# A change to a kernel

A Trainium2 kernel in raw Bass. Each change is traced through the code before it is run; then its result is given, and at the end why.

## The inputs

From the reference program:

~~~python
D_MODEL = 1024
BATCH = 1
SEQ = 512
DEPTH = 2
N_MIXERS = 2
N_SUBLAYERS = 3
ATTN_HEADS = 8
ATTN_HEAD_DIM = D_MODEL // (2 * ATTN_HEADS)
ATTN_V_DIM = 2 * ATTN_HEAD_DIM
Q_BLOCK = 128
NUM_BUCKETS = 32
MAX_DISTANCE = 128
HGRN_EXPAND = 128
HGRN_HEADS = D_MODEL // HGRN_EXPAND
HGRN_FORGET_DIM = HGRN_HEADS * HGRN_EXPAND
HGRN_HEAD_V = D_MODEL // HGRN_HEADS
HGRN_CHUNK = 64
D_FF = 2816
N_ATTN_LAYERS = (DEPTH + 1) // 2
N_HGRN_LAYERS = DEPTH // 2
EPS = 1e-6
DEPTH_2 = 1
GLA_HEADS = 4
GLA_DK = 48
GLA_DV = 96
GLA_GATE_RANK = 16
GLA_GATE_NORM = 16.0
GLA_CHUNK = 64
DSA_HEADS = 6
DSA_DH = 64
IDX_HEADS = 4
IDX_DIM = 32
TOPK_MAX = 256
QUERY_BLOCK = 128
POOL_GROUPS = 4
POOL_GC = 64
POOL_WINDOWS = (2, 4, 8, 16)
REL_BUCKETS = 32
REL_MAX_DIST = 128
GLA_W = GLA_HEADS * GLA_DV
DSA_W = DSA_HEADS * DSA_DH
POOL_W = POOL_GROUPS * POOL_GC
D_MIX = GLA_W + DSA_W + POOL_W
IN_COLS = sum(IN_SIZES)
_drawn_inputs = setup_inputs
def setup_inputs(seed=0):
    out = dict(first_inputs(seed))
    for name, value in second_inputs(seed + 1).items():
        if name != "x":
            out[name + "_2"] = value
    return out
def setup_inputs(seed=0):
    import zlib
    import numpy as np
    out = dict(_drawn_inputs(seed))
    spreads = {}
    factors = {'norm_g': 4.046,
     'attn_q_gain': 8.0,
     'attn_k_gain': 8.0,
     'attn_subln_gain': 8.0,
     'hgrn_out_gain': 25.08,
     'gla_gate_b_2': 18.137,
     'gla_norm_g_2': 22.685,
     'rel_bias_2': 64.0,
     'pool_scale_2': 18.654,
     'norm_g_2': 3.616,
     'gla_gate_w2_2': 3.954}
    for name, (base, spread) in spreads.items():
        noise = np.random.default_rng([zlib.crc32(name.encode()), seed]).standard_normal(out[name].shape)
        drawn = base * np.exp(spread * noise) if base else spread * noise
        out[name] = jnp.asarray(drawn.astype(out[name].dtype))
    for name, factor in factors.items():
        out[name] = (out[name] * factor).astype(out[name].dtype)
    return out
~~~

## The kernel

This version passes the check below. Parts that the changes do not touch are left out, as marked.

~~~python
from contextlib import ExitStack
import concourse.bass as bass
from concourse import mybir
P = 128
T = 512
D = 1024
KD = D // P
TT = T // P
FF = 2816
KF = FF // P
KH = KF // 2
SLOT = KH * P
# ... lines 13 to 16 left out
GH, GK, GV = 4, 48, 96
DH = 6
# ... lines 19 to 21 left out
TOEP = 4
# ... lines 23 to 61 left out
SECOND = second_blocks()
NATURAL = ("gv", "dv")
UP, DOWN = 2 * KF, 2 * KD
FIRST = {}
# ... lines 66 to 68 left out
    FIRST[_name] = _at
# ... lines 70 to 76 left out
class Line:
    def __init__(self, eng, own):
        self.eng, self.own, self.count, self.last, self.i, self.per = eng, own, {}, None, None, {}
    def __call__(self, ins, sem=None):
        sem = sem or self.own
        ins.then_inc(sem, 1)
        self.count[sem.name] = self.count.get(sem.name, 0) + 1
        self.last = sem
        return ins
    def value(self, sem):
        n = self.count.get(sem.name, 0)
        per = self.per.get(sem.name, 0)
        return self.i * per + n if self.i is not None and per else n
    def settle(self):
        if self.last is not None:
            self.eng.wait_ge(self.last, self.value(self.last))
    def loop(self, first, end, body, per):
        if end <= first:
            return
        self.settle()
        per = {s.name: k for s, k in per}
        start = dict(self.count)
        with self.eng.Fori(0, end - first) as i:
            self.i, self.per = i, per
            body(i)
            self.i, self.per = None, {}
        for name in set(self.count) | set(per):
            had = self.count.get(name, 0) - start.get(name, 0)
            assert had == per.get(name, 0), (name, had, per.get(name, 0))
            self.count[name] = start.get(name, 0) + (end - first) * had
def program(nc, x, c, ada_w, ada_b, norm_g, ffn_w_in, ffn_w_down, attn_w_qkv, attn_w_o, attn_q_gain,
# ... lines 108 to 111 left out
    with ctx:
        def sb(name, shape, dt=F32, where=ctx):
            return where.enter_context(nc.sbuf_tensor(name, shape, dt))
        def sem(name):
            return ctx.enter_context(nc.semaphore(name))
        xT = sb("xT", [P, KD, T])
        h_hi = sb("h_hi", [P, KD, T], F32R)
        h_lo = sb("h_lo", [P, KD, T], F32R)
        raw = sb("raw", [P, 4, SLOT])
        w_hi = sb("w_hi", [P, 2, SLOT], F32R)
        w_lo = sb("w_lo", [P, 2, SLOT], F32R)
        ada = sb("ada", [P, 4, D])
        ada_sum = sb("ada_sum", [P, D])
        ident = sb("ident", [P, P])
        ones = sb("ones", [P, P])
        halves = sb("halves", [P, P])
        rows = sb("rows", [P, 2, P])
        cols = sb("cols", [P, 2, P])
        mod = sb("mod", [P, 18 * KD])
# ... lines 131 to 136 stand in the diff
        rstd = sb("rstd", [P, T])
        lnt = sb("lnt", [P, T])
        tmp = sb("tmp", [P, 4, T])
        eight = sb("eight", [P, 3, 8])
        gend = sb("gend", [P, 2, 8])
        ph = ExitStack()
# ... lines 143 to 217 left out
        B = [ctx.enter_context(nc.psum_tensor(f"bank{i}", [P, T], F32)) for i in range(8)]
        bias_dram = nc.dram_tensor("bias_scratch", (2, 8, P, 640), F32)
        bias_line = nc.dram_tensor("bias_lines", (HEADS + DH, 640), F32)
        landed = [sem(f"landed{i}") for i in range(4)]
        first_landed = [sem(f"first_landed{i}") for i in range(16)]
        ada_landed = [sem(f"ada_landed{i}") for i in range(4)]
        hi_ready = sem("hi_ready")
# ... lines 225 to 230 stand in the diff
        ada_done = sem("ada_done")
        ada_turned = sem("ada_turned")
        ada_summed = sem("ada_summed")
        quads_ready = sem("quads_ready")
        setup = sem("setup")
# ... lines 236 to 249 left out
        x_ready = sem("x_ready")
        sq_ready = sem("sq_ready")
        sum_ready = sem("sum_ready")
        rms_ps = sem("rms_ps")
        rstd_ready = sem("rstd_ready")
        t_ready = sem("t_ready")
        hhi_ready = sem("hhi_ready")
        h_ready = sem("h_ready")
        silu_ready = sem("silu_ready")
        g_ready = sem("g_ready")
        gt_ready = sem("gt_ready")
# ... lines 261 to 357 left out
        def plus(i, per, base):
            return base if i is None else i * per + base
# ... lines 360 to 362 left out
        def landings(n):
            total = 0
            for m in range(n % 4, n + 1, 4):
                if m >= FIRST["OUT"]:
                    total += 2
                elif m >= FIRST["P2"]:
                    total += len(SECOND[m - FIRST["P2"]][2])
                else:
                    total += 1
            return 16 * total
# ... lines 373 to 393 left out
        def final_pe(pe):
            final_turn(pe, KD - 2)
            pe.wait_ge(sum_ready, (KD - 1) * 7)
# ... lines 397 to 399 left out
            last.then_inc(rms_ps, 1)
            pe.wait_ge(sq_ready, KD * 8)
# ... lines 402 to 404 left out
            last.then_inc(rms_ps, 1)
# ... lines 406 to 410 left out
        def final_act(act, line):
# ... lines 412 to 417 left out
            for t in (0, 2):
                for a, b in FIN:
                    line(nc.scalar.activation(out_rows[:, t, a * P:b * P], final_source(t, a, b), ACT.Copy,
                                              scale=token_rstd(t)), fin_even)
        def final_dve(dve, line):
            dve.wait_ge(rms_ps, 8)
            line(nc.vector.tensor_copy(small[:, 60:64], B[5][:, 0:TT]))
            dve.wait_ge(rms_ps, 9)
            line.settle()
            line(nc.vector.tensor_tensor(small[:, 60:64], small[:, 60:64], B[6][:, 0:TT], ALU.add), fin_sum)
            dve.wait_ge(rstd_ready, 8)
# ... lines 429 to 436 left out
        def load_ada(pool, q, kk, l, col, i=None):
            pool.wait_ge(ada_used, plus(i, 8, 8 * (q - 1) + kk - 3 if 8 * (q - 2) + kk >= 4 else 8))
# ... lines 439 to 479 left out
        NEXT = ("F0", "QKV", "F1", "F2", "HIN", "F3", "P2")
        HALVED = {FIRST[name] + 2: m for m, name in enumerate(NEXT)}
        HALF = KD * P // 2
        def first_half_hi(act, line, m):
            n = FIRST[NEXT[m]] + 2
            act.wait_ge(landed[n % 4], landings(n))
            act.wait_ge(half_used, m + 1)
            line(nc.scalar.activation(w_hi[:, n % 2, 0:HALF], raw[:, n % 4, 0:HALF], ACT.Copy), half_hi)
        def first_half_lo(dve, line, m):
            n = FIRST[NEXT[m]] + 2
# ... lines 490 to 495 stand in the diff
                x = 2 * IN_H[n]
                return tuple(half[:, x:x + 2, :].rearrange("p a n -> p (a n)")[:, a:b] for half in (h_hi, h_lo))
            return w_hi[:, n % 2, a:b], w_lo[:, n % 2, a:b]
        def weights_pe(pe, n, k, i=None):
            if n in HALVED and i is None:
                if k == 0:
                    pe.wait_ge(half_lo, HALVED[n] + 1)
                elif k == KD // 2:
                    pe.wait_ge(lo_ready, n + 1)
            elif k == 0:
                pe.wait_ge(lo_ready, plus(i, 4, n + 1))
        def split_hi(act, line, n, i=None):
            if n >= BLOCKS:
                return
            k = tiles_of(n)
            base = landings(n)
            if n in HALVED:
                act.wait_ge(used, n - 1)
                line(nc.scalar.activation(w_hi[:, n % 2, HALF:KD * P], raw[:, n % 4, HALF:KD * P], ACT.Copy), hi_ready)
                return
            act.wait_ge(landed[n % 4], plus(i, 16, base))
            if n in IN_H:
                act.wait_ge(used, FIRST["WO"])
            elif n - 2 in IN_H:
                act.wait_ge(used, n - 3)
            elif n >= 2:
                act.wait_ge(used, plus(i, 4, n - 1))
            if k == 9:
                line(nc.scalar.activation(w_hi[0:GV, n % 2, 0:GH * P], raw[0:GV, n % 4, 0:GH * P], ACT.Copy))
                line(nc.scalar.activation(w_hi[:, n % 2, GH * P:9 * P], raw[:, n % 4, GH * P:9 * P], ACT.Copy), hi_ready)
            else:
                line(nc.scalar.activation(w_place(n, 0, k * P)[0], raw[:, n % 4, 0:k * P], ACT.Copy), hi_ready)
        def split_lo(dve, line, n, i=None):
            if n >= BLOCKS:
                return
            k = tiles_of(n)
            dve.wait_ge(hi_ready, plus(i, 4, n + 1))
            if n in HALVED:
                line(nc.vector.tensor_tensor(w_lo[:, n % 2, HALF:KD * P], raw[:, n % 4, HALF:KD * P],
                                             w_hi[:, n % 2, HALF:KD * P].bitcast(F32), ALU.subtract), lo_ready)
                return
            if k == 9:
                line(nc.vector.tensor_tensor(w_lo[0:GV, n % 2, 0:GH * P], raw[0:GV, n % 4, 0:GH * P],
                                             w_hi[0:GV, n % 2, 0:GH * P].bitcast(F32), ALU.subtract))
                line(nc.vector.tensor_tensor(w_lo[:, n % 2, GH * P:9 * P], raw[:, n % 4, GH * P:9 * P],
                                             w_hi[:, n % 2, GH * P:9 * P].bitcast(F32), ALU.subtract), lo_ready)
            else:
                hi, lo = w_place(n, 0, k * P)
# ... lines 544 to 549 stand in the diff
            bank = back_bank(n, j)
            xj = xT[:, bass.ds(jj, 1), :].rearrange("p a n -> p (a n)") if i is not None else xT[:, j, :]
            gc = gate_col[:, bass.ds(jj, 1)] if i is not None else gate_col[:, j:j + 1]
            line(nc.vector.scalar_tensor_tensor(out=xj, in0=bank[:, :], scalar=gc, in1=xj,
# ... lines 554 to 559 stand in the diff
                return
            dve.wait_ge(sq_ready, line.value(x_ready))
            line(nc.vector.tensor_tensor(sumsq[:, :], sumsq[:, :], sq[:, :], ALU.add), sum_ready)
        def residual_act(act, line, n, count, j, i=None):
            jj = plus(i, 2, j)
            if j == KD - 1:
                nc.scalar.preload_act_table_set("natural_log_exp_and_others")
                split_hi(act, line, n + 2)
# ... lines 568 to 573 stand in the diff
                weights_pe(pe, n, k, i)
                if waits:
                    pe.wait_ge(waits[0], waits[1] + k)
                r = rows_of[k] if rows_of else P
                wh, wl = (w[0:r] for w in w_place(n, k * P, (k + 1) * P))
                end = k == len(xs) - 1
                nc.tensor.matmul(out_ap, wh, xh, start=(k == 0), stop=False)
                nc.tensor.matmul(out_ap, wh, xl, start=False, stop=False)
                last = nc.tensor.matmul(out_ap, wl, xh, start=False, stop=end)
            last.then_inc(used, 1)
        H_TILES = [(h_hi[:, k, :], h_lo[:, k, :]) for k in range(KD)]
        def product_pair(pe, m, banks):
            n = FIRST[NEXT[m]]
            pe.wait_ge(lo_ready, n + 2)
            for k, (xh, xl) in enumerate(H_TILES):
                pe.wait_ge(hhi_ready, KD * m + k + 1)
                for b in range(2):
                    s = (n + b) % 2
                    nc.tensor.matmul(banks[b][:, :], w_hi[:, s, k * P:(k + 1) * P], xh, start=(k == 0), stop=False)
                    nc.tensor.matmul(banks[b][:, :], w_lo[:, s, k * P:(k + 1) * P], xh, start=False, stop=False)
                pe.wait_ge(h_ready, KD * m + k + 1)
                for b in range(2):
                    s = (n + b) % 2
                    last = nc.tensor.matmul(banks[b][:, :], w_hi[:, s, k * P:(k + 1) * P], xl, start=False,
                                            stop=(k == KD - 1))
                    if k == KD - 1:
                        last.then_inc(used, 1)
                    elif k == KD // 2 - 1 and b == 0:
                        last.then_inc(half_used, 1)
        def product_part(pe, n, bank, part, waits=None):
            for k in range(4 * part, 4 * part + 4):
                weights_pe(pe, n, k)
                if waits:
                    pe.wait_ge(waits[0], waits[1] + k)
                xh, xl = H_TILES[k]
                wh, wl = w_hi[:, n % 2, k * P:(k + 1) * P], w_lo[:, n % 2, k * P:(k + 1) * P]
# ... lines 610 to 612 left out
            if part == 1:
                last.then_inc(used, 1)
        def product_rows(pe, n, bank, width=P, waits=None):
# ... lines 616 to 618 left out
            for t in range(TT):
                o = bank[:, t * width:(t + 1) * width]
                for k in range(KD):
                    xh, xl = h_hi[:, k, t * P:(t + 1) * P], h_lo[:, k, t * P:(t + 1) * P]
                    wh = w_hi[:, n % 2, k * P:k * P + width]
                    wl = w_lo[:, n % 2, k * P:k * P + width]
# ... lines 625 to 627 left out
            last.then_inc(used, 1)
# ... lines 629 to 631 left out
        def norm_pe(pe, m):
            pe.wait_ge(sum_ready, (KD - 1) * m)
            nc.tensor.matmul(B[5][:, :], ones[:, :], sumsq[:, :], start=True, stop=False)
            idle_turns(4)
            pe.wait_ge(sq_ready, KD * (m + 1))
            nc.tensor.matmul(B[5][:, :], ones[:, :], sq[:, :], start=False, stop=True).then_inc(rms_ps, 1)
            idle_turns(14)
        def first_norm_pe(pe):
            pe.wait_ge(diag_ready, TT)
            for t in range(TT):
                s = slice(t * P, (t + 1) * P)
                last = nc.tensor.matmul(B[5][:, s], ones[:, :], tmp[:, 2, s], start=True, stop=True)
            last.then_inc(rms_ps, 1)
        def norm_root_act(act, line, m):
            act.wait_ge(rms_ps, m + 1)
            line(nc.scalar.activation(lnt[:, :], B[5][:, :], ACT.Ln, bias=eps_c, scale=1.0 / D))
# ... lines 648 to 653 stand in the diff
                act.wait_ge(t_ready, KD * m + j + 1)
                shift = mod[:, 24 * m + j:24 * m + j + 1] if m < 6 else small[:, 7:8]
                line(nc.scalar.activation(h_hi[:, j, :], tmp[:, j % 4, :], ACT.Identity, bias=shift), hhi_ready)
                if j == 5:
                    first_half_hi(act, line, m)
# ... lines 659 to 664 stand in the diff
                    line(nc.vector.tensor_scalar(gate_col[:, :], mod[:, 24 * m + 16:24 * m + 24],
                                                 1.0 if m % 3 == 1 else 0.5, None, ALU.mult))
                line.settle()
                line(nc.vector.tensor_tensor(scale_col[:, :], scale_col[:, :], cols[:, 0, 8 * m:8 * m + 8], ALU.mult))
            else:
                line(nc.vector.tensor_copy(scale_col[:, :], cols[:, 0, 8 * m:8 * m + 8]))
                line(nc.vector.memset(gate_col[:, :], 1.0))
            dve.wait_ge(rms_ps, m + 1)
            line(nc.vector.memset(sumsq[:, :], 0.0))
            line.settle()
            dve.wait_ge(rstd_ready, m + 1)
            def lower(j):
                dve.wait_ge(hhi_ready, KD * m + j + 1)
                shift = mod[:, 24 * m + j:24 * m + j + 1] if m < 6 else small[:, 7:8]
                line(nc.vector.scalar_tensor_tensor(out=h_lo[:, j, :], in0=tmp[:, j % 4, :], scalar=shift,
                                                    in1=h_hi[:, j, :].bitcast(F32), op0=ALU.add,
                                                    op1=ALU.subtract), h_ready)
            for j in range(KD):
                if j >= 4:
                    dve.wait_ge(h_ready, KD * m + j - 3)
# ... lines 685 to 690 left out
            first_half_lo(dve, line, m)
        NORM_OF = {"F0": 0, "QKV": 1, "F1": 2, "F2": 3, "HIN": 4, "F3": 5, "P2": 6}
        RES_OF = {"F0": 1, "WO": 2, "F1": 3, "F2": 4, "HO": 5, "F3": 6, "OUT": 7}
        def ffn_pe(pe, name, fidx, q0, parts):
            n0 = FIRST[name]
            def up(n, i, m):
# ... lines 697 to 706 stand in the diff
            if parts:
                ada_quads_pe(pe, q0, parts)
            pe.wait_ge(g_ready, 1 + KF * (fidx + 1))
            xb = KD * RES_OF[name]
            with pe.Fori(0, KD // 2) as i:
                for s in range(2):
                    pe.wait_ge(x_ready, plus(i, 2, xb + s - 1))
                    bank = B[s][:, :]
                    for b in range(2):
                        n = n0 + UP + 2 * s + b
                        pe.wait_ge(lo_ready, plus(i, 4, n + 1))
                        for k in range(KH):
# ... lines 719 to 721 left out
                            wh, wl = w_hi[:, n % 2, k * P:(k + 1) * P], w_lo[:, n % 2, k * P:(k + 1) * P]
# ... lines 723 to 725 left out
                        last.then_inc(used, 1)
# ... lines 727 to 738 left out
        def ada_turn_dve(dve, line, q, i=None):
            dve.wait_ge(ada_used, plus(i, 8, 8 * q))
            for half in range(2):
                line(nc.vector.transpose(tmp[:, 2 + half, :], ada_sum[:, half * T:(half + 1) * T]), ada_turned)
        def ada_sums(dve, line, q, slot, i=None):
            for half in range(2):
                dve.wait_ge(ada_turned, plus(i, 2, 2 * (q - 2) + half + 1))
# ... lines 746 to 790 left out
        def ada_dve(dve, line, q, kk, i=None):
# ... lines 792 to 794 left out
            else:
                dve.wait_ge(ada_landed[kk % 4], plus(i, 32, 16 * (2 * (q - 2) + kk // 4 + 1)))
                tile = ada[:, kk % 4, :]
            if kk == 0:
                if q == 2:
                    dve.wait_ge(ada_done, 2)
                elif q > 2 and q != 9:
                    dve.wait_ge(ada_turned, plus(i, 2, 2 * (q - 2)))
                line(nc.vector.tensor_scalar(ada_sum[:, :], tile, cact[:, 0:1], None, ALU.mult), ada_used)
            else:
                dve.wait_ge(ada_used, plus(i, 8, 8 * (q - 1) + kk))
                line(nc.vector.scalar_tensor_tensor(out=ada_sum[:, :], in0=tile, scalar=cact[:, kk:kk + 1],
                                                    in1=ada_sum[:, :], op0=ALU.mult, op1=ALU.add), ada_used)
        def ada_take(dve, line):
            dve.wait_ge(ada_done, 2)
            line(nc.vector.tensor_tensor(mod[:, 0:16], B[4][:, 0:16], cols[:, 1, 0:16], ALU.add))
            line.settle()
# ... lines 812 to 826 stand in the diff
            up(n0, None, 0)
            k = 1
            line.loop(k, KF // 2 - 1, lambda i: up(n0 + 4 * k, i, k), ((hi_ready, 4), (silu_ready, 2), (ghi_ready, 2)))
            up(n0 + 4 * (KF // 2 - 1), None, KF // 2 - 1)
            xb = KD * RES_OF[name]
            def down(n, i, m):
                for s in range(2):
# ... lines 834 to 846 stand in the diff
                            ada_dve(dve, line, q0 + m - 1, kk, i)
                    if ada_end and s == 1:
                        ada_turn_dve(dve, line, q0 + m - 1, i)
                    if ada_begin and s == 1:
                        for kk in (0, 1):
# ... lines 852 to 863 stand in the diff
                        ada_dve(dve, line, q0 + m, 2, i)
                    dve.wait_ge(ghi_ready, plus(i, 2, f0 + 1))
                    f = bass.ds(plus(i, 2, 2 * m + s), 1)
                    line(nc.vector.tensor_tensor(g_lo[:, f, :].rearrange("p a n -> p (a n)"), tmp[:, s, :],
                                                 g_hi[:, f, :].rearrange("p a n -> p (a n)").bitcast(F32),
# ... lines 869 to 874 stand in the diff
            k = parts + 1
            line.loop(k, KF // 2 - 1, lambda i: up(n0 + 4 * k, i, k, False, False), per)
            up(n0 + 4 * (KF // 2 - 1), None, KF // 2 - 1, False, False)
            if parts:
                ada_quads_dve(dve, line, q0, parts)
            if n0 == 0:
                line(nc.vector.tensor_scalar(gate_col[:, :], mod[:, 16:24], 0.5, None, ALU.mult))
# ... lines 882 to 890 stand in the diff
            for j in range(skip, KD):
                if name == "WO" and j < 6:
                    pe.wait_ge(x_ready, xb + j - 3)
                elif j >= 2:
                    pe.wait_ge(x_ready, xb + j - 1)
                elif by_tile:
# ... lines 897 to 900 left out
                product(pe, FIRST[name] + j, back_bank(FIRST[name] + j, j)[:, :], xs, waits=(y_ready, ybase) if by_tile and j == 0 else None,
                        rows_of=rows_of)
        def back_act(act, line, name):
            for j in range(KD):
# ... lines 905 to 907 left out
                elif j or name != "OUT":
                    split_hi(act, line, FIRST[name] + j + 1)
                residual_act(act, line, FIRST[name] + j, KD * RES_OF[name] + j + 1, j)
                if name == "WO" and j < 2:
                    split_hi(act, line, FIRST[name] + j + 4)
# ... lines 913 to 919 stand in the diff
                elif j or name != "OUT":
                    split_lo(dve, line, FIRST[name] + j + 1)
                residual_dve(dve, line, FIRST[name] + j, j)
                if name == "WO" and j < 2:
                    split_lo(dve, line, FIRST[name] + j + 4)
# ... lines 925 to 983 left out
        def rows_dve(dve, line, base, heads, comps, extra):
            s_t = a_of(comps)
            n = heads * TT
            def maxima(u):
# ... lines 988 to 992 left out
                for cc in range(comps):
                    if comps == 2:
                        bias = toep1[:, h, T - w:T]
# ... lines 996 to 999 left out
                    else:
                        bias = toepr[:, h % TOEP, T - w:T]
# ... lines 1002 to 1040 left out
        def rows_act(act, line, base, pv_base, heads, comps, extra):
# ... lines 1042 to 1044 left out
            def late(u, first):
# ... lines 1046 to 1048 left out
            def step(u):
                if u < n:
# ... lines 1051 to 1053 left out
                    for cc in range(comps):
                        line(nc.scalar.activation(s_t[:, u % 3, cc, 0:w], s_t[:, u % 3, cc, 0:w], ACT.Exp,
                                                  bias=m_col(u, cc), accum_out=l_col(u, cc)),
# ... lines 1057 to 1088 left out
        def head_out_dve(dve, line, m, osb, gain, ors, y, gate=None, y1=None):
# ... lines 1090 to 1114 left out
        def attention_pe(pe):
            n0 = FIRST["QKV"]
            def sums(h):
# ... lines 1118 to 1120 left out
                nc.tensor.matmul(B[7][:, :], ones[:, :], osq1[:, :], start=True, stop=True).then_inc(o_ss, 1)
            def aux(b):
# ... lines 1123 to 1125 left out
                if b % 3 < 2:
                    nc.tensor.matmul(B[2][:, :], halves[:, :], sq[:, :], start=True, stop=True).then_inc(headss, 1)
# ... lines 1128 to 1161 left out
        def wo_part(pe, j, tiles):
            n = FIRST["WO"] + j
            for k in tiles:
                if k == 0:
                    pe.wait_ge(lo_ready, n + 1)
# ... lines 1167 to 1173 left out
                wh, wl = w_place(n, k * P, (k + 1) * P)
# ... lines 1175 to 1177 left out
                if k == KD - 1:
                    last.then_inc(used, 1)
        def attention_act(act, line):
# ... lines 1181 to 1194 left out
            def copy(b):
                h = b // 3
                act.wait_ge(used, n0 + b + 1)
# ... lines 1198 to 1206 left out
            step, late = rows_act(act, line, 0, 0, HEADS, 2,
# ... lines 1208 to 1270 left out
        def product_quarter(pe, n, bank, part, waits=None):
            for k in (2 * part, 2 * part + 1):
                weights_pe(pe, n, k)
                if waits:
                    pe.wait_ge(waits[0], waits[1] + k)
                xh, xl = H_TILES[k]
                wh, wl = w_hi[:, n % 2, k * P:(k + 1) * P], w_lo[:, n % 2, k * P:(k + 1) * P]
# ... lines 1278 to 1280 left out
            if part == 3:
                last.then_inc(used, 1)
        def hgrn_pe(pe):
# ... lines 1284 to 1311 left out
            def sums(h):
# ... lines 1313 to 1315 left out
                nc.tensor.matmul(B[7][:, :], ones[:, :], sq[:, :], start=True, stop=True).then_inc(o_ss, 1)
# ... lines 1317 to 1374 left out
        def hgrn_act(act, line):
            a = nc.scalar
            n0 = FIRST["HIN"]
            def gates(b, j):
                act.wait_ge(used, n0 + b + 1)
# ... lines 1380 to 1393 left out
            def query(b, j):
                act.wait_ge(used, n0 + b + 1)
# ... lines 1396 to 1398 left out
            def value(b, j):
                act.wait_ge(used, n0 + b + 1)
                if j:
                    act.wait_ge(vt_ps, j)
                line(a.activation(hvT[:, :], hgrn_bank(b)[:, :], ACT.Copy), v_copied)
# ... lines 1404 to 1425 left out
            def gate(b, j):
                act.wait_ge(used, n0 + b + 1)
# ... lines 1428 to 1608 left out
        Y_TILES = [0, 1, 2, 3, 7, 8, 4, 5, 6]
# ... lines 1610 to 1621 left out
        def y_act(act, line, m):
            y_made(act, m)
            if m == GH:
                act.wait_ge(used, FIRST["OUT"])
            r = GV if m < GH else P
            line(nc.scalar.activation(y_pair(Y_TILES[m])[0][0:r], y_source(m), ACT.Copy), y_hi)
        def y_dve(dve, line, m):
            dve.wait_ge(y_hi, M2 + m + 1)
            r = GV if m < GH else P
            hi, lo = y_pair(Y_TILES[m])
            line(nc.vector.tensor_tensor(lo[0:r], y_source(m), hi[0:r].bitcast(F32), ALU.subtract), y_ready)
        def out_part(pe, j, ms):
# ... lines 1634 to 1640 left out
            for m in ms:
# ... lines 1642 to 1645 left out
                hi, lo = y_pair(k)
                wh, wl = w_hi[0:r, n % 2, k * P:(k + 1) * P], w_lo[0:r, n % 2, k * P:(k + 1) * P]
# ... lines 1648 to 1724 left out
        def second_pe(pe):
# ... lines 1726 to 1818 left out
            def gla_sum(h):
# ... lines 1820 to 1823 left out
                t_.matmul(B[7][:, :], ones[0:GV, :], sq[0:GV, :], start=True, stop=True).then_inc(o_ss, 1)
# ... lines 1825 to 1885 left out
        def second_act(act, line):
            s_ = nc.scalar
            n0 = FIRST["P2"]
            def evict(b):
                kind, t, _ = SECOND[b]
                act.wait_ge(used, n0 + b + 1)
# ... lines 1892 to 1918 left out
            def relu(n):
# ... lines 1920 to 1923 left out
                line(s_.activation(work[:, 4 + n % 2, 0:(i + 1) * P], B[2 + n % 2][:, 0:(i + 1) * P], ACT.Relu,
                                   scale=32.0 ** -0.5), ix_r)
# ... lines 1926 to 1930 left out
            def decays(t):
# ... lines 1932 to 1938 left out
                for ch in range(8):
                    s = slice(64 * ch, 64 * ch + 64)
                    line(s_.activation(gE[:, 2, s], tmp[:, 2 + t, s], ACT.Exp, scale=1.0 / 16,
                                       bias=gend[:, t, ch:ch + 1]), gl_e if ch == 7 else None)
# ... lines 1943 to 1975 left out
            row_step, late = rows_act(act, line, U2, PV2 + GH, DH, 1, ((4, out_pair),))
# ... lines 1977 to 2020 left out
        def second_dve(dve, line):
# ... lines 2022 to 2134 left out
            for s in range(END):
# ... lines 2136 to 2155 left out
                if s == TOP_AT + 20:
                    dve.wait_ge(ix_k, line.value(ix_k))
# ... lines 2158 to 2191 left out
        def _(sp):
# ... lines 2193 to 2195 left out
            def load(n, src, i=None, k=KD):
                if n >= 4 or i is not None:
                    sp.wait_ge(lo_ready, plus(i, 4, n - 3))
                sp.dma_start(slot(n, k), src).then_inc(landed[n % 4], 16)
# ... lines 2200 to 2231 left out
            with sp.Fori(0, 2) as i:
                for b in range(12):
                    sp.wait_ge(lo_ready, plus(i, 12, FIRST["QKV"] + b - 3))
                    sp.dma_start(slot(b, KD), qkv_v[0][:, :, bass.ds(plus(i, 4 * P, (b % 3) * D + (b // 3) * P), P)])\
                        .then_inc(landed[b % 4], 16)
# ... lines 2237 to 2245 left out
            for b, (kind, t, pieces) in enumerate(SECOND):
                n = FIRST["P2"] + b
                sp.wait_ge(lo_ready, n - 3)
                for m, (col, width, at) in enumerate(pieces):
                    sp.dma_start(slot(n, KD)[:, :, at:at + width],
                                 in2_v[0][:, :, col:col + width]).then_inc(landed[n % 4], 16)
            for j in range(KD):
                n = FIRST["OUT"] + j
                sp.wait_ge(lo_ready, n - 3)
                sp.dma_start(slot(n, 9)[0:GV, 0:GH, :],
                             w_out_2[0, 0:GH * GV, j * P:(j + 1) * P].rearrange("(k p) n -> p k n", p=GV))\
                    .then_inc(landed[n % 4], 16)
                sp.dma_start(slot(n, 9)[:, GH:9, :],
                             w_out_2[0, GH * GV:, j * P:(j + 1) * P].rearrange("(k p) n -> p k n", p=P))\
                    .then_inc(landed[n % 4], 16)
# ... lines 2261 to 2269 left out
        def _(pool):
# ... lines 2271 to 2312 left out
            pool.wait_ge(used, FIRST["P2"])
            second_pool(pool, line)
        @block.scalar
        def _(act):
# ... lines 2317 to 2376 left out
        def _(dve):
# ... lines 2378 to 2400 left out
            dve.wait_ge(sq_ready, KD)
# ... lines 2402 to 2454 left out
        def _(pe):
# ... lines 2456 to 2458 left out
            def turn_x(j):
                if j >= 4:
                    pe.wait_ge(x_ready, j - 3)
# ... lines 2462 to 2475 left out
            pe.wait_ge(x_ready, KD)
# ... lines 2477 to 2482 left out
            ada_row_pe(pe)
            ada_pe(pe, 1)
            ffn_pe(pe, "F0", 0, 2, 7)
            norm_pe(pe, 1)
            attention_pe(pe)
# ... lines 2488 to 2501 stand in the diff
            final_pe(pe)
def bucket_table():
    import math
    import numpy as np
    dist = 511 - np.arange(640)
# ... lines 2507 to 2548 left out
~~~

## The check

Each version is built for the chip and then run in the instruction-level simulator with its race detector on. The run must end, and the outputs must be finite and agree with the reference within bounds. A version can fail by a data race, a semaphore race, a deadlock, NaN or inf, wrong values, a read of memory that it has not written, or a refusal by the build. The simulator fills memory that was never written with NaN and refuses most reads of bytes that still belong to an earlier tile. The race detector takes semaphore waits and drains, with what follows from them, as order. Queue order serves between TensorE's matmuls and transposes, except in the row-tile case below; on another engine it does not order a compute instruction's write after an earlier compute instruction's read, whatever the distance. It also counts as data races, when nothing orders them, two engines on one PSUM bank and 32-partition quadrant, reads included; two matmuls from different row tiles of one tiling mode into one bank and quadrant; and two Pool instructions in which different Q7 cores both read or both write the same 16 partitions, the cores being counted from each operand's start partition. A wait on an engine's compute instruction covers its earlier compute instructions. Most reads of SBUF or PSUM bytes last written under another tensor's name are refused, padding included.

## Change 1, to the kernel above

~~~diff
--- before.py
+++ after.py
@@ -131,6 +131,7 @@
         cact = sb("cact", [P, KD])
         scale_col = sb("scale_col", [P, KD])
         gate_col = sb("gate_col", [P, KD])
+        shift_col = sb("shift_col", [P, 2])
         small = sb("small", [P, 64])
         sumsq = sb("sumsq", [P, T])
         sq = sb("sq", [P, T])
@@ -225,6 +226,14 @@
         lo_ready = sem("lo_ready")
         used = sem("used")
         half_used = sem("half_used")
+        uhi_ready = sem("uhi_ready")
+        ulo_ready = sem("ulo_ready")
+        u_used = sem("u_used")
+        sum_full = sem("sum_full")
+        shift_sum = sem("shift_sum")
+        shift_ps = sem("shift_ps")
+        shift_col_ready = sem("shift_col_ready")
+        unscaled = sem("unscaled")
         half_hi = sem("half_hi")
         half_lo = sem("half_lo")
         ada_used = sem("ada_used")
@@ -490,6 +499,117 @@
             dve.wait_ge(half_hi, m + 1)
             line(nc.vector.tensor_tensor(w_lo[:, n % 2, 0:HALF], raw[:, n % 4, 0:HALF],
                                          w_hi[:, n % 2, 0:HALF].bitcast(F32), ALU.subtract), half_lo)
+        DEFERRED = (2, 3, 5)
+        U_AT = {2: {3: (0, 1), 4: (2, 3), 5: (4, 5), 6: (6,), 7: (7,)}}
+        def deferred_before(m):
+            return DEFERRED.index(m)
+        def u_tiles(m, j):
+            return U_AT[m].get(j, ()) if m in U_AT else (j,)
+        def u_parts(j, i):
+            if i is None:
+                return xT[:, j, :], h_hi[:, j, :], h_lo[:, j, :], scale_col[:, j:j + 1]
+            jj = bass.ds(plus(i, 2, j), 1)
+            return tuple(t[:, jj, :].rearrange("p a n -> p (a n)") for t in (xT, h_hi, h_lo)) + (scale_col[:, jj],)
+        def u_hi_act(act, line, m, j, i=None):
+            for k in u_tiles(m, j):
+                xj, hi, _, scale = u_parts(k, i)
+                line(nc.scalar.activation(hi, xj, ACT.Copy, scale=scale), uhi_ready)
+        def u_lo_dve(dve, line, m, j, i=None):
+            for k in u_tiles(m, j):
+                dve.wait_ge(uhi_ready, plus(i, 2, KD * deferred_before(m) + k + 1))
+                xj, hi, lo, scale = u_parts(k, i)
+                line(nc.vector.scalar_tensor_tensor(out=lo, in0=xj, scalar=scale, in1=hi.bitcast(F32), op0=ALU.mult,
+                                                    op1=ALU.subtract), ulo_ready)
+        def scale_dve(line, m):
+            line(nc.vector.tensor_scalar(scale_col[:, :], mod[:, 24 * m + 8:24 * m + 16], 1.0, None, ALU.add))
+            line.settle()
+            line(nc.vector.tensor_tensor(scale_col[:, :], scale_col[:, :], cols[:, 0, 8 * m:8 * m + 8], ALU.mult))
+            line.settle()
+        def shift_sum_dve(dve, line, m, b):
+            n = FIRST[NEXT[m]] + b
+            acc = tmp[:, 3, b * P:(b + 1) * P]
+            dve.wait_ge(landed[n % 4], landings(n))
+            for k in range(KD):
+                tile = raw[:, n % 4, k * P:(k + 1) * P]
+                s = mod[:, 24 * m + k:24 * m + k + 1]
+                line.settle()
+                if k == 0:
+                    line(nc.vector.tensor_scalar(acc, tile, s, None, ALU.mult))
+                else:
+                    line(nc.vector.scalar_tensor_tensor(out=acc, in0=tile, scalar=s, in1=acc, op0=ALU.mult, op1=ALU.add),
+                         shift_sum if k == KD - 1 else None)
+        def deferred_pair(pe, m, banks):
+            n, d = FIRST[NEXT[m]], deferred_before(m)
+            pe.wait_ge(shift_sum, 2 * (d + 1))
+            for b in range(2):
+                last = nc.tensor.matmul(B[4][:, b:b + 1], tmp[:, 3, b * P:(b + 1) * P], ones[:, 0:1], start=True,
+                                        stop=True)
+            last.then_inc(shift_ps, 1)
+            for b in range(2):
+                s = (n + b) % 2
+                pe.wait_ge(x_ready, KD * m + KD - 1 + b)
+                pe.wait_ge(lo_ready, n + b + 1)
+                for k, (uh, ul) in enumerate(H_TILES):
+                    if b == 0:
+                        pe.wait_ge(ulo_ready, KD * d + k + 1)
+                    wh, wl = w_hi[:, s, k * P:(k + 1) * P], w_lo[:, s, k * P:(k + 1) * P]
+                    nc.tensor.matmul(banks[b][:, :], wh, uh, start=(k == 0), stop=False)
+                    nc.tensor.matmul(banks[b][:, :], wl, uh, start=False, stop=False)
+                    last = nc.tensor.matmul(banks[b][:, :], wh, ul, start=False, stop=(k == KD - 1))
+                    if k == KD - 1:
+                        last.then_inc(used, 1)
+                    elif b == 1:
+                        last.then_inc(u_used, 1)
+                    elif k == KD // 2 - 1:
+                        last.then_inc(half_used, 1)
+                    if b == 0 and k == 2:
+                        pe.wait_ge(sum_full, d + 1)
+                        nc.tensor.matmul(B[5][:, :], ones[:, :], sumsq[:, :], start=True, stop=True).then_inc(rms_ps, 1)
+        def deferred_norm_act(act, line, m, after):
+            n, d = FIRST[NEXT[m]], deferred_before(m)
+            norm_root_act(act, line, m)
+            if after:
+                nc.scalar.preload_act_table(after)
+            first_half_hi(act, line, m)
+            split_hi(act, line, n + 2)
+            for j in range(KD):
+                if j < KD - 1:
+                    act.wait_ge(u_used, (KD - 1) * d + j + 1)
+                else:
+                    act.wait_ge(used, n + 2)
+                act.wait_ge(t_ready, KD * m + j + 1)
+                line(nc.scalar.activation(h_hi[:, j, :], tmp[:, j % 4, :], ACT.Identity,
+                                          bias=mod[:, 24 * m + j:24 * m + j + 1]), hhi_ready)
+            split_hi(act, line, n + 3)
+        def deferred_norm_dve(dve, line, m):
+            n, d = FIRST[NEXT[m]], deferred_before(m)
+            line(nc.vector.tensor_scalar(gate_col[:, :], mod[:, 24 * m + 16:24 * m + 24],
+                                         1.0 if m % 3 == 1 else 0.5, None, ALU.mult))
+            dve.wait_ge(shift_ps, d + 1)
+            line(nc.vector.tensor_copy(shift_col[:, :], B[4][:, 0:2]), shift_col_ready)
+            dve.wait_ge(rstd_ready, m + 1)
+            def lower(j):
+                dve.wait_ge(hhi_ready, KD * m + j + 1)
+                line(nc.vector.scalar_tensor_tensor(out=h_lo[:, j, :], in0=tmp[:, j % 4, :],
+                                                    scalar=mod[:, 24 * m + j:24 * m + j + 1],
+                                                    in1=h_hi[:, j, :].bitcast(F32), op0=ALU.add,
+                                                    op1=ALU.subtract), h_ready)
+            for j in range(KD):
+                if j >= 4:
+                    dve.wait_ge(h_ready, KD * m + j - 3)
+                line(nc.vector.scalar_tensor_tensor(out=tmp[:, j % 4, :], in0=xT[:, j, :],
+                                                    scalar=scale_col[:, j:j + 1], in1=rstd[:, :],
+                                                    op0=ALU.mult, op1=ALU.mult), t_ready)
+                if j:
+                    lower(j - 1)
+                if j == 2:
+                    first_half_lo(dve, line, m)
+                    split_lo(dve, line, n + 2)
+            lower(KD - 1)
+            split_lo(dve, line, n + 3)
+            for b in range(2):
+                dve.wait_ge(used, n + b + 1)
+                line(nc.vector.tensor_tensor(B[b][:, :], B[b][:, :], rstd[:, :], ALU.mult), unscaled)
         IN_H = {FIRST["WO"] + 2: 0, FIRST["WO"] + 3: 1}
         def w_place(n, a, b):
             if n in IN_H:
@@ -544,6 +664,10 @@
                 line(nc.vector.tensor_tensor(lo, raw[:, n % 4, 0:k * P], hi.bitcast(F32), ALU.subtract), lo_ready)
         def back_bank(n, j):
             return B[j] if n in IN_H else B[j % 2]
+        RESIDUAL_END = {FIRST["F0"] + UP: 1, FIRST["WO"]: 2, FIRST["F1"] + UP: 3, FIRST["F2"] + UP: 4, FIRST["HO"]: 5,
+                        FIRST["F3"] + UP: 6, FIRST["OUT"]: 7}
+        def stage_after(n):
+            return RESIDUAL_END[max(first for first in RESIDUAL_END if first <= n)]
         def residual_dve(dve, line, n, j, i=None):
             jj = plus(i, 2, j)
             dve.wait_ge(used, plus(i, 4, n + 1))
@@ -554,6 +678,16 @@
                                                 op0=ALU.mult, op1=ALU.add), x_ready)
             if n >= FIRST["OUT"]:
                 final_gain_dve(dve, line, j)
+            m = stage_after(n)
+            if m in DEFERRED:
+                dve.wait_ge(sq_ready, line.value(x_ready))
+                line(nc.vector.tensor_tensor(sumsq[:, :], sumsq[:, :], sq[:, :], ALU.add),
+                     sum_full if j == KD - 1 else sum_ready)
+                u_lo_dve(dve, line, m, j, i)
+                if j == KD - 1:
+                    split_lo(dve, line, n + 2)
+                    line.settle()
+                return
             if j == KD - 1:
                 split_lo(dve, line, n + 2)
                 line.settle()
@@ -568,6 +702,8 @@
             act.wait_ge(x_ready, plus(i, 2, count))
             xj = xT[:, bass.ds(jj, 1), :].rearrange("p a n -> p (a n)") if i is not None else xT[:, j, :]
             line(nc.scalar.activation(sq[:, :], xj, ACT.Square), sq_ready)
+            if stage_after(n) in DEFERRED:
+                u_hi_act(act, line, stage_after(n), j, i)
         def product(pe, n, out_ap, xs, i=None, waits=None, rows_of=None):
             last = None
             for k, (xh, xl) in enumerate(xs):
@@ -648,6 +784,9 @@
             line.settle()
             line(nc.scalar.activation(rstd[:, :], lnt[:, :], ACT.Exp, scale=-0.5), rstd_ready)
         def norm_act(act, line, m, after):
+            if m in DEFERRED:
+                deferred_norm_act(act, line, m, after)
+                return
             if m:
                 norm_root_act(act, line, m)
             for j in range(KD):
@@ -659,6 +798,9 @@
             if after:
                 nc.scalar.preload_act_table(after)
         def norm_dve(dve, line, m):
+            if m in DEFERRED:
+                deferred_norm_dve(dve, line, m)
+                return
             if m < 6:
                 line(nc.vector.tensor_scalar(scale_col[:, :], mod[:, 24 * m + 8:24 * m + 16], 1.0, None, ALU.add))
                 if m:
@@ -697,10 +839,14 @@
                 for s in range(2):
                     pe.wait_ge(g_ready, plus(i, 2, 1 + KF * fidx + 2 * m + s))
                     if m == s == 0:
-                        product_pair(pe, NORM_OF[name], B)
+                        if NORM_OF[name] in DEFERRED:
+                            deferred_pair(pe, NORM_OF[name], B)
+                        else:
+                            product_pair(pe, NORM_OF[name], B)
                         continue
                     for b in range(2):
-                        product(pe, n + 2 * s + b, B[2 * s + b][:, :], H_TILES, i)
+                        fresh = (h_ready, KD * NORM_OF[name] + 1) if b == m == 0 and NORM_OF[name] in DEFERRED else None
+                        product(pe, n + 2 * s + b, B[2 * s + b][:, :], H_TILES, i, waits=fresh)
             up(n0, None, 0)
             with pe.Fori(0, KF // 2 - 1) as i:
                 up(n0 + 4, i, 1)
@@ -812,15 +958,25 @@
         def ffn_act(act, line, name, fidx, parts):
             n0 = FIRST[name]
             def up(n, i, m):
+                late = NORM_OF[name] in DEFERRED and m == 0
                 for s in range(2):
-                    if m or s:
+                    if (m or s) and not late:
                         split_hi(act, line, n + 2 * s + 1, i)
-                    split_hi(act, line, n + 2 * s + 2, i)
+                    if not late:
+                        split_hi(act, line, n + 2 * s + 2, i)
                     f0 = KF * fidx + 2 * m + s
-                    act.wait_ge(used, plus(i, 4, n + 2 * s + 1))
+                    if late and s == 0:
+                        act.wait_ge(unscaled, 2 * deferred_before(NORM_OF[name]) + 1)
+                    else:
+                        act.wait_ge(used, plus(i, 4, n + 2 * s + 1))
                     if f0:
                         act.wait_ge(gt_ready, plus(i, 2, f0))
-                    line(nc.scalar.activation(sq[:, :], B[2 * s][:, :], ACT.Silu), silu_ready)
+                    if late and s == 0:
+                        act.wait_ge(shift_col_ready, deferred_before(NORM_OF[name]) + 1)
+                        line(nc.scalar.activation(sq[:, :], B[0][:, :], ACT.Silu, bias=shift_col[:, 0:1]), silu_ready)
+                        split_hi(act, line, n + 4)
+                    else:
+                        line(nc.scalar.activation(sq[:, :], B[2 * s][:, :], ACT.Silu), silu_ready)
                     act.wait_ge(gt_ready, plus(i, 2, f0 + 1))
                     fi = g_hi[:, bass.ds(plus(i, 2, 2 * m + s), 1), :].rearrange("p a n -> p (a n)")
                     line(nc.scalar.activation(fi, tmp[:, s, :], ACT.Copy), ghi_ready)
@@ -834,13 +990,15 @@
                     split_hi(act, line, n + 2 * s + 1, i)
                     split_hi(act, line, n + 2 * s + 2, i)
                     residual_act(act, line, n + 2 * s + 1, xb + 2 * m + s + 1, 2 * m + s, i)
-            line.loop(0, KD // 2 - 1, lambda i: down(n0 + UP, i, 0), ((hi_ready, 4), (sq_ready, 2)))
+            u_per = ((uhi_ready, 2),) if RES_OF[name] in DEFERRED else ()
+            line.loop(0, KD // 2 - 1, lambda i: down(n0 + UP, i, 0), ((hi_ready, 4), (sq_ready, 2)) + u_per)
             down(n0 + UP + 4 * (KD // 2 - 1), None, KD // 2 - 1)
         def ffn_dve(dve, line, name, fidx, q0, parts):
             n0 = FIRST[name]
             def up(n, i, m, ada_end, ada_begin):
+                late = NORM_OF[name] in DEFERRED and m == 0
                 for s in range(2):
-                    if m or s:
+                    if (m or s) and not late:
                         split_lo(dve, line, n + 2 * s + 1, i)
                     if ada_end and s == 0:
                         for kk in (3, 4, 5, 6):
@@ -852,12 +1010,19 @@
                             ada_dve(dve, line, q0 + m, kk, i)
                     if ada_end and s == 1:
                         ada_sums(dve, line, q0 + m - 1, m - 1, i)
-                    split_lo(dve, line, n + 2 * s + 2, i)
+                    if not late:
+                        split_lo(dve, line, n + 2 * s + 2, i)
                     f0 = KF * fidx + 2 * m + s
                     dve.wait_ge(used, plus(i, 4, n + 2 * s + 2))
                     dve.wait_ge(silu_ready, plus(i, 2, f0 + 1))
                     dve.wait_ge(g_ready, plus(i, 2, f0 + 2))
-                    line(nc.vector.tensor_tensor(tmp[:, s, :], sq[:, :], B[2 * s + 1][:, :], ALU.mult), gt_ready)
+                    if late and s == 0:
+                        dve.wait_ge(unscaled, 2 * deferred_before(NORM_OF[name]) + 2)
+                        line(nc.vector.scalar_tensor_tensor(out=tmp[:, 0, :], in0=B[1][:, :], scalar=shift_col[:, 1:2],
+                                                            in1=sq[:, :], op0=ALU.add, op1=ALU.mult), gt_ready)
+                        split_lo(dve, line, n + 4)
+                    else:
+                        line(nc.vector.tensor_tensor(tmp[:, s, :], sq[:, :], B[2 * s + 1][:, :], ALU.mult), gt_ready)
                     if ada_end and s == 0:
                         ada_dve(dve, line, q0 + m - 1, 7, i)
                     if ada_begin and s == 1:
@@ -869,6 +1034,9 @@
                                                  ALU.subtract), g_ready)
             per = ((lo_ready, 4), (gt_ready, 2), (g_ready, 2))
             up(n0, None, 0, False, parts > 0)
+            if NORM_OF[name] in DEFERRED:
+                line(nc.vector.memset(sumsq[:, :], 0.0))
+                line.settle()
             line.loop(1, parts, lambda i: up(n0 + 4, i, 1, True, True), per + ((ada_used, 8), (ada_turned, 2), (ada_summed, 2)))
             if parts:
                 up(n0 + 4 * parts, None, parts, True, False)
@@ -882,9 +1050,16 @@
             def down(n, i, m):
                 for s in range(2):
                     split_lo(dve, line, n + 2 * s + 1, i)
+                    if m and s and RES_OF[name] in DEFERRED:
+                        for b in range(2):
+                            shift_sum_dve(dve, line, RES_OF[name], b)
                     split_lo(dve, line, n + 2 * s + 2, i)
                     residual_dve(dve, line, n + 2 * s + 1, 2 * m + s, i)
-            line.loop(0, KD // 2 - 1, lambda i: down(n0 + UP, i, 0), ((lo_ready, 4), (x_ready, 2), (sum_ready, 2)))
+            u_per = ()
+            if RES_OF[name] in DEFERRED:
+                scale_dve(line, RES_OF[name])
+                u_per = ((ulo_ready, 2),)
+            line.loop(0, KD // 2 - 1, lambda i: down(n0 + UP, i, 0), ((lo_ready, 4), (x_ready, 2), (sum_ready, 2)) + u_per)
             down(n0 + UP + 4 * (KD // 2 - 1), None, KD // 2 - 1)
         def back_pe(pe, name, ybase, tiles, rows_of=None, pair=None, by_tile=False, skip=0):
             xb = KD * RES_OF[name]
@@ -913,7 +1088,12 @@
                 if name == "OUT" and j:
                     final_copy_act(act, line, j - 1)
         def back_dve(dve, line, name):
+            m = RES_OF[name]
+            if m in DEFERRED:
+                scale_dve(line, m)
             for j in range(KD):
+                if m in DEFERRED and j in (KD - 3, KD - 2):
+                    shift_sum_dve(dve, line, m, j - KD + 3)
                 if name == "WO":
                     if j >= 5:
                         split_lo(dve, line, FIRST[name] + j + 1)
@@ -2488,14 +2668,11 @@
             for j in range(WO_BEGUN):
                 wo_part(pe, j, range(KD - 1 if j < 3 else 2, KD))
             back_pe(pe, "WO", HEADS, KD, None, lambda k: (y1_hi[:, k, :], y1_lo[:, k, :]), skip=WO_BEGUN)
-            norm_pe(pe, 2)
             ffn_pe(pe, "F1", 1, 9, 9)
-            norm_pe(pe, 3)
             ffn_pe(pe, "F2", 2, 0, 0)
             norm_pe(pe, 4)
             hgrn_pe(pe)
             back_pe(pe, "HO", HEADS + 1, KD, None, lambda k: (yh_hi[:, k, :], yh_lo[:, k, :]), True)
-            norm_pe(pe, 5)
             ffn_pe(pe, "F3", 3, 0, 0)
             norm_pe(pe, 6)
             second_pe(pe)
~~~

### Trace

1. The diff in order.
 - `shift_col` [P,2] and eight semaphores are added.
 - A helper block adds `u_hi_act`/`u_lo_dve` (h_hi, h_lo), `scale_dve` (scale_col), `shift_sum_dve` (tmp slot 3, raw), `deferred_pair` (B[0], B[1], B[4], B[5]) and the two deferred norms.
 - `stage_after` maps a block to its stage.
 - `residual_dve`/`residual_act` gain the last sum (`sum_full`) and the u tiles.
 - `norm_act`/`norm_dve` dispatch on `DEFERRED` = (2, 3, 5).
 - `ffn_pe` picks the pair and adds h_ready waits on block n+2.
 - `ffn_act`/`ffn_dve` move the splits of n+2, n+3, n+4, add the shift and memset sumsq.
 - `ffn_dve` (the shift sums in its `down`) and `back_dve` call the scale and shift sums.
 - Three `norm_pe` calls go.

2. Algebra. h = x·scale·rstd + shift, so W'h = rstd·W'(x·scale) + W'shift. `shift_sum_dve` forms acc[d,f] over eight k. The matmul of acc against `ones[:, 0:1]` sums partitions into B[4][f,b]. rstd is equal on all partitions, so the elementwise multiply is right. Silu takes column 0 as bias, and the up product takes column 1. The values agree.

3. Stage mapping. Down blocks of F1 start at FIRST["F1"]+44, giving stage 3. WO gives 2, HO 5, F2 4, F3 6. Deferred ends are WO, F1 and HO; deferred starts are F1, F2 and F3. They match.

4. Do u tiles overwrite live weights in WO? WO+2 occupies h tiles 0-1, WO+3 tiles 2-3. `U_AT` writes 0-1 at j=3, behind x_ready of j=3, behind `used` WO+4, so WO+2 is done. Tiles 2-3 come at j=4. Each tile's x is already updated. In F1 down and HO, the x_ready of j=0 follows a product that PE issues after every read of the old h tiles. No live operand is hit.

5. Counts in the loops. ACT per trip: hi_ready 4, sq_ready 2, uhi_ready 2. DVE: lo_ready 4, x_ready 2, sum_ready 2, ulo_ready 2. Trips i=0,1,2 cover tiles 0-5; the tail does 6 and 7. For m=3, i=1, j=0 the wait is 2+8+1=11, the third tile of the second set. sum_ready still gets 7 a stage, since the eighth sum goes to `sum_full`, so the final (KD-1)*7 = 49 holds. The assertions in `Line.loop` hold.

6. raw slots. Let N be the next ffn's first block. In F1 down, m=3, s=1: split N-1, shift sums of N and N+1, split N, then the residual splits N+1. The load of N+1 needs lo_ready N-2, already passed. The load of N+4 needs lo_ready N+1, which follows both readers in DVE order through a wait on a later instruction. In WO at j=5, splits reach WO+5 (count WO+6) and the load of WO+8 needs WO+5. At j=6 split 6 is done and WO+9 needs WO+6. HO gives the same counts. Neither overwrite nor cycle.

7. Sumsq. Zeroing comes from norm 1 for stage 2, F1's up for 3, F2's for 4, norm 4 for 5, and F3's for 6. Each new memset follows the DVE wait on rstd_ready, hence the PE read. Successive sums are ordered by x_ready → Square → sq_ready.

8. The pair, m=2, d=0. PE waits shift_sum 2, writes B[4], then x_ready 23 (B[0] evacuated at j=6), lo_ready N+1 and ulo_ready k+1. After k=2 it waits sum_full 1 and writes B[5]. DVE reaches sum_full at j=7 needing only product j=7 and ACT's Square. b=1 waits x_ready 24, lo_ready N+2. The half_used increment after b=0, k=3 frees slot N's first half. Could PE's wait block its own suppliers? They need nothing from the pair, so it closes. Both B[4] starts clear bits only, per the Trainium skill's PSUM page, so column 0 survives.

9. Deferred norm cycle. ACT: root, first half (half_used 3), split N+2 (`used` N+1), then h_hi[j] behind u_used j+1. u_used gets seven increments at b=1, k=0..6; j=7 uses `used` N+2. DVE: t0, t1, lower 0, t2, lower 1, then half_lo and split N+2, whose ACT partners precede all h_hi writes. Slot reuse at j=4 waits h_ready 8m+1. tmp slot 3 at j=3 follows `shift_ps`. h_hi was also read by `u_lo_dve`; ACT's u_used wait follows PE's ulo_ready wait. No cycle, no free write.

10. Late up. ACT reads B[0] after unscaled 2d+1, while DVE may scale B[1], another bank. DVE reads B[1] after 2d+2. Then both split N+4, needing `used` N+3. Does product N+2 wait for this tile's g? PE asks 2+KF·fidx at s=1. DVE itself asks g_ready f0+2 before making tile f0, so the count must begin at 2 and 2+KF·fidx is met already. N+2 also needs h_ready and half_lo, already issued. N+3 needs lo_ready N+4 from the norm. This resolves without a cycle. Splits total N+2..N+4, and the next trip starts at N+5, so none is skipped or doubled.

11. Small columns. `scale_dve` reads mod right after `ada_quads_dve`, whose body is left out. In the passing F0, a printed instruction reads mod[:, 16:24] there with no wait between, so the helper evidently settles what it wrote; for columns 80-87 the body would decide. `scale_dve` settles between its two writes and after. ACT's scale reads of the prior stage precede uhi_ready. gate_col is rewritten after the residual's settle. shift_col reaches ACT through `shift_col_ready` and DVE through `unscaled`.

12. tmp slot 3 and B[4] before the shift sum. `line.settle()` orders DVE's own readers. In WO and HO, j=5 follows finished products and so every y. Some attention readers are left out, so nothing is inferred from them.

13. Operands. ACT Copy with a column scale is used in `final_act`. A loop-indexed scale column on ACT is new; gate_col has the same form on DVE. The in-place PSUM multiply has one PSUM input and an fp32 output, which the Trainium skill's PSUM page allows. `shift_col` adds 8 bytes of data per partition.

14. Weighing. No fault is met on the printed lines. The riskiest access is ACT's overwrite of h_hi while the pair still streams u tiles; `act.wait_ge(u_used, (KD - 1) * d + j + 1)` closes it. The left-out `ada_quads_dve` and the register-indexed ACT scale leave some doubt. The forecast is that the version passes.

Verdict before the run: it passes the check (chance of passing: 77 in 100).

### Result

The version passed the check. It also gave the right result on a Trainium2 chip.

## Why change 1 passed

A near version failed with a data race:

~~~text
RaceCondition: Single-core race (core 0)
READ(h_hi) without proper synchronization with prior op WRITE(h_hi) which is Activation instruction #437, but this READ is only synchronized with Activation instructions through #436.
Prior Instruction I-2390 : ACT Activation wait:S[t_ready]>=19 out=[dt.float32r@h_hi_set+1024:[[4096, 128], [1, 512]]] in=[dt.float32@tmp_set+1024:[[2048, 128], [1, 512]], dt.float32@mod_set+50:[[144, 128], [1, 1]], 1, 0] func=ActivationFunctionType.Identity  update:S[hhi_ready]++1
[cut]
~~~

From that version to this one:

~~~diff
--- before.py
+++ after.py
@@ -846,5 +846,6 @@
                         continue
                     for b in range(2):
-                        product(pe, n + 2 * s + b, B[2 * s + b][:, :], H_TILES, i)
+                        fresh = (h_ready, KD * NORM_OF[name] + 1) if b == m == 0 and NORM_OF[name] in DEFERRED else None
+                        product(pe, n + 2 * s + b, B[2 * s + b][:, :], H_TILES, i, waits=fresh)
             up(n0, None, 0)
             with pe.Fori(0, KF // 2 - 1) as i:
~~~

The easiest place to break is the first ordinary product after a deferred pair. `deferred_pair` streams the unnormalised tiles, and then ACT and DVE rewrite the same `h_hi` and `h_lo` with the normalised ones. For m=0, s=1, block N+2 (N the first block of that ffn) reads them. PE's g_ready wait there concerns older work. `weights_pe` at k=0 waits `half_lo`; DVE issues `first_half_lo` at j == 2, after `lower(1)`, so that wait covers `h_hi` tiles 0 and 1 only.

The near version's message fits this. `t_ready>=19` is 8·2+2+1, `mod_set+50` is 24·2+2 and `h_hi_set+1024` is tile 2, written by ACT #437; the read is ordered only through #436. The reader is cut off and is likely the k=2 matmul of that block.

This version passes `fresh = (h_ready, KD * NORM_OF[name] + 1)`, and `product` waits 17+k before tile k when m=2. `lower(k)` raises h_ready after waiting for `hhi_ready`, so one wait covers both halves of the tile. N+3 and later blocks follow in TensorE queue order. The deciding rule, that the read of each rewritten tile must be ordered after that tile's write, comes from the check's statement and the message. The opposite overwrite is held by the `u_used` and `used` waits.

The trace in hindsight. The forecast was right. Step 9 closed the overwrite direction and even listed `lower 1, then half_lo`, the order that explains why a weight wait reaches tile 1 only. The read direction got one clause in step 10, "N+2 also needs h_ready and half_lo, already issued", used to exclude a cycle; no step showed that `fresh` is what orders tiles 2 onwards, and step 14 named another access as riskiest. Steps 11 and 12 rested on left-out lines: `ada_quads_dve`, and the attention readers of `tmp` and `B[4]`. The pass settles those doubts for the checker, and with it the register-indexed ACT scale; the chip run gave the right result too.

To carry over. When an operand buffer is filled a second time while its first contents are still being consumed, check both directions tile by tile: the writer's wait for the old reads, and the next reader's wait for each new tile. For a wait borrowed from the weights, find where in the producer's loop it is raised and count the tiles it covers.
